# A change to a kernel

A Trainium2 kernel in raw Bass for eight cores. Each change is traced through the code before it is run; then its result is given, and at the end why.

## The inputs

From the reference program:

~~~python
D_MODEL = 1024
BATCH = 8
SEQ = 4096
DEPTH = 1
POOL_WIDTH = D_MODEL // 2
POOL_WINDOWS = (2, 4, 8, 16)
POOL_GROUPS = len(POOL_WINDOWS)
POOL_GROUP_DIM = POOL_WIDTH // POOL_GROUPS
HEAD_DIM = 64
ATTN_WIDTH = D_MODEL - POOL_WIDTH
ATTN_HEADS = ATTN_WIDTH // HEAD_DIM
MIX_WIDTH = POOL_WIDTH + ATTN_WIDTH
MOBA_BLOCK = 256
MOBA_TOPK = 3
Q_CHUNK = 128
ROPE_THETA = 10000.0
MEM_LEN = 256
XATTN_HEADS = 4
XATTN_HEAD_DIM = D_MODEL // XATTN_HEADS
D_FF = 2816
CONV_WIDTH = 3
EPS = 1e-6
def setup_inputs(seed: int = 0) -> dict:
    key = jax.random.key(seed)
    ks = jax.random.split(key, 24)
    f32 = jnp.float32
    def nrm(k, shape, scale):
        return jax.random.normal(k, shape, f32) * scale
    def gain(k, shape):
        return 1.0 + 0.1 * jax.random.normal(k, shape, f32)
    L = DEPTH
    return {
        'x': jax.random.normal(ks[0], (BATCH, SEQ, D_MODEL), f32),
        'mem': jax.random.normal(ks[1], (BATCH, MEM_LEN, D_MODEL), f32),
        'norm_mix_g': gain(ks[2], (L, D_MODEL)),
        'w_in': nrm(ks[3], (L, D_MODEL, POOL_WIDTH + 3 * ATTN_WIDTH), D_MODEL ** -0.5),
        'pool_w': nrm(ks[4], (L, POOL_GROUPS, POOL_GROUP_DIM, POOL_GROUP_DIM), POOL_GROUP_DIM ** -0.5),
        'pool_scale': gain(ks[5], (L, POOL_WIDTH)),
        'q_norm_g': gain(ks[6], (L, HEAD_DIM)),
        'k_norm_g': gain(ks[7], (L, HEAD_DIM)),
        'w_out': nrm(ks[8], (L, MIX_WIDTH, D_MODEL), MIX_WIDTH ** -0.5),
        'norm_xattn_g': gain(ks[9], (L, D_MODEL)),
        'norm_mem_g': gain(ks[10], (L, D_MODEL)),
        'w_xq': nrm(ks[11], (L, D_MODEL, D_MODEL), D_MODEL ** -0.5),
        'w_xkv': nrm(ks[12], (L, D_MODEL, 2 * D_MODEL), D_MODEL ** -0.5),
        'xq_norm_g': gain(ks[13], (L, XATTN_HEAD_DIM)),
        'xk_norm_g': gain(ks[14], (L, XATTN_HEAD_DIM)),
        'w_xo': nrm(ks[15], (L, D_MODEL, D_MODEL), D_MODEL ** -0.5),
        'norm_ffn_g': gain(ks[16], (L, D_MODEL)),
        'w_up': nrm(ks[17], (L, D_MODEL, 2 * D_FF), D_MODEL ** -0.5),
        'conv_w': nrm(ks[18], (L, CONV_WIDTH, 2 * D_FF), CONV_WIDTH ** -0.5),
        'conv_b': nrm(ks[19], (L, 2 * D_FF), 0.01),
        'w_down': nrm(ks[20], (L, D_FF, D_MODEL), D_FF ** -0.5),
    }
~~~

## The kernel

This version passes the check below. Parts that the changes do not touch are left out, as marked.

~~~python
from contextlib import ExitStack
import numpy as np
import concourse.bass as bass
import concourse.mybir as mybir
from concourse.bass_utils import run_bass_kernel_spmd
F32 = mybir.dt.float32
BF16 = mybir.dt.bfloat16
AF = mybir.ActivationFunctionType
ALU = mybir.AluOpType
P = 128
T = 512
NT = 8
S = 4096
D = 1024
KC = 8
# ... lines 16 to 22 left out
V_GMIX, V_GX, V_GMEM, V_GFFN, V_PSC, V_QG, V_KG, V_XQG, V_XKG, V_CW, V_CB, NV = 0, 8, 16, 24, 32, 36, 37, 38, 40, 42, 174, 218
# ... lines 24 to 32 left out
UNITS = [8 * (2 * a + 4) for a in range(NT)]
UNIT0 = [sum(UNITS[:a]) for a in range(NT + 1)]
MIXER = {0: ("u", 0), 3: ("pw", 0), 4: ("u", 1), 9: ("pw", 1), 10: ("u", 2), 17: ("pw", 2), 18: ("u", 3), 26: ("pw", 3)}
def ring_entries(i):
    mixer = [MIXER[k] for k in sorted(MIXER)] if i + 1 < NT else []
# ... lines 38 to 40 left out
    for n in range(2 * NC):
        if i + 1 < NT and n in MIXER:
# ... lines 43 to 45 left out
ENTRIES = [len(ring_entries(i)) for i in range(-1, NT)]
ENTRY0 = {i: sum(ENTRIES[:i + 1]) for i in range(-1, NT + 1)}
PIECES = {"u": (0, 4, 8), "gate": (0, 4, 8), "val": (0, 4, 8), "pw": (0, 1), "down": (0, 6, 12, 17, 22)}
def together(i):
    a = i + 1
    units = attention_units(a) if a < NT else []
    squares = list(range(KC)) if a + 1 < NT else []
# ... lines 53 to 65 left out
    def unit(m):
        if m >= 3 and m - 3 in begins:
            values(m - 3)
        order.append(("scores", m))
        if m >= 2 and m - 2 not in begins:
            values(m - 2)
    def values(m):
        order.append(("values", m))
        kind, h, kt = units[m]
        if kind == "single" and kt == 4 * a + 3:
            order.append(("end", h))
            if h % 2:
                later.extend([("rec", h - 1), ("rec", h), ("mix", h // 2)])
    for n, (e, k0, k1) in enumerate(pieces):
# ... lines 80 to 84 left out
        if m == len(units) and done < 0:
            if units:
                values(m - 2)
                values(m - 1)
# ... lines 89 to 117 left out
    if done < 0 and units:
        values(m - 2)
        values(m - 1)
    order += later
    order += [("square", c) for c in squares]
    if a + 1 < NT:
        order.append(("squares", 0))
    return units, entries, order
def build_program():
# ... lines 127 to 133 left out
    w_qk = din("w_qk", [8, P, 1024])
# ... lines 135 to 159 left out
    XT = sb("XT", [P, KC, T], F32)
    XS = sb("XS", [P, 4, T], F32)
    OST = sb("OST", [P, 2, T], F32)
    HT = sb("HT", [P, KC, T], BF16)
# ... lines 164 to 167 left out
    R_N = sb("R_N", [P, T], F32)
    R_1 = sb("R_1", [P, T], F32)
    SQX = sb("SQX", [P, 2, T], BF16)
    ACC = sb("ACC", [P, T], F32)
# ... lines 172 to 224 left out
    def vcol(c):
        return VEC[:, c:c + 1]
    def sem(name):
        return es.enter_context(nc.semaphore(name))
    ld_sp, ld_cb, ld_pool, ld_mem, ld_cos, ld_sin, st_k = (
        sem(n) for n in ("ld_sp", "ld_cb", "ld_pool", "ld_mem", "ld_cos", "ld_sin", "st_k"))
    ld_x = [sem(f"ld_x{c}") for c in range(KC)]
    st_y = [sem(f"st_y{s}") for s in range(2)]
    ld_xs = [sem(f"ld_xs{s}") for s in range(4)]
    ld_k = [sem(f"ld_k{s}") for s in range(2)]
    ld_w = [sem(f"ld_w{s}") for s in range(SLOTS)]
    st_w = [sem(f"st_w{s}") for s in range(SLOTS)]
    pe_sm, pe_mk, pe_mv, pe_s1, pe_qk, pe_sa, pe_rot, pe_gate, pe_v, pe_bias, pe_u, pe_pw, pe_s, pe_o = (
        sem(n) for n in ("pe_sm", "pe_mk", "pe_mv", "pe_s1", "pe_qk", "pe_sa", "pe_rot", "pe_gate", "pe_v", "pe_bias",
                         "pe_u", "pe_pw", "pe_s", "pe_o"))
    pe_wo, pe_ss, pe_xq, pe_sx, pe_xs, pe_xd, pe_xo, pe_xw, pe_up, pe_dn = (
        sem(n) for n in ("pe_wo", "pe_ss", "pe_xq", "pe_sx", "pe_xs", "pe_xd", "pe_xo", "pe_xw", "pe_up", "pe_dn"))
    a_sm, a_rm, a_s1, a_rn1, a_sa, a_r2, a_xsb, a_v, a_bias, a_pt = (
        sem(n) for n in ("a_sm", "a_rm", "a_s1", "a_rn1", "a_sa", "a_r2", "a_xsb", "a_v", "a_bias", "a_pt"))
    a_ss, a_rn, a_sx, a_xr2, a_xpt, a_rden, a_conv, a_tanh = (
        sem(n) for n in ("a_ss", "a_rn", "a_sx", "a_xr2", "a_xpt", "a_rden", "a_conv", "a_tanh"))
    v_init, v_mh, v_mk, v_mv, v_ht1, v_t1, v_t2, v_fin, v_km, v_g, v_bb, v_pl, v_end, v_mix, a_end = (
        sem(n) for n in ("v_init", "v_mh", "v_mk", "v_mv", "v_ht1", "v_t1", "v_t2", "v_fin", "v_km", "v_g", "v_bb",
# ... lines 248 to 254 stand in the diff
        what = (key[0], key[2]) if len(key) == 3 else None
        again = what in kept
        place = None
        n = len(loads)
        if what and not again:
            place = kept[what] = len(kept)
            stores[n % SLOTS] += 1
        first[key] = n
        cols = src.shape[1]
        loads.append((kept_d[kept[what], :, 0:cols] if again else src, done, count, place, stores[n % SLOTS]))
    for i in range(-1, NT):
        a = i + 1
        if i >= 0:
# ... lines 268 to 279 stand in the diff
        if i < 0:
            for j in range(4):
                weight(("xkv", 4 + j), w_xkv[4 + j], pe_mv, 2 * j + 2)
        if i >= 0:
            for j in range(4):
                weight(("xo", i, j), w_xo[j], pe_xw, 8 * i + 2 * j + 2)
        for kind, g in ring_entries(i):
            if kind == "u":
                weight(("u", a, g), w_u[g], pe_u, 4 * a + g + 1)
            if kind == "gate":
                weight(("up", i, g), w_up[g], pe_up, 44 * i + 2 * g + 2)
            if kind == "down":
                for half in range(2):
                    weight(("down", i, 2 * g + half), w_dn[2 * g + half], pe_dn, 16 * i + 2 * g + half + 1)
    def w_slot(n):
        cols = loads[n][0].shape[1]
        return WR[:, n % SLOTS, 0:cols]
    def mask_no(a):
        return max(a - 2, 0)
    def sp_program(sp):
        sp.dma_start(out=VEC[:], in_=vecs_d).then_inc(ld_sp, 16)
        def stage(a, n):
            if n >= 4:
                if n < 12:
                    sp.wait_ge(g_sq, 8 * (a - 1) + n - 3)
                else:
                    sp.wait_ge(v_ht1, 8 * a + n - 11)
            elif a > 1:
# ... lines 308 to 314 left out
        def residual(i, oc):
            sp.dma_start(out=XT[:, oc, :], in_=xT[:, oc, i * T:(i + 1) * T]).then_inc(ld_x[oc], 16)
# ... lines 317 to 319 left out
        for i in range(-1, NT):
            a = i + 1
            if a < NT:
# ... lines 323 to 341 left out
            if a + 1 < NT:
# ... lines 343 to 345 left out
            for what, m in order:
# ... lines 347 to 351 left out
                elif what == "square":
                    stage(a + 1, m + 4)
                elif what == "empty" and entries[m][0] == "down":
                    oc = entries[m][1]
                    sp.wait_ge(v_empty, ENTRY0[i] + m + 1)
                    if i + 1 < NT:
                        residual(i + 1, oc)
                    sp.dma_start(out=yT[:, oc, i * T:(i + 1) * T], in_=OST[:, oc % 2, :]).then_inc(st_y[oc % 2], 16)
        for s in range(2):
            sp.wait_ge(st_y[s], 16 * 4 * NT)
    def pool_program(pool):
        pool.dma_start(out=CB[:], in_=cst_d).then_inc(ld_cb, 16)
        own_n = [0]
        def own(ins):
            ins.then_inc(g_own, 1)
            own_n[0] += 1
        def own_wait():
            pool.wait_ge(g_own, own_n[0])
        def load(n):
            if n >= len(loads):
                return
            if n >= SLOTS:
                _, done, count, place, upto = loads[n - SLOTS]
                pool.wait_ge(done, count)
                if place is not None:
                    pool.wait_ge(st_w[n % SLOTS], 16 * upto)
            pool.dma_start(out=w_slot(n), in_=loads[n][0]).then_inc(ld_w[n % SLOTS], 16)
        def store(n):
            if n < len(loads) and loads[n][3] is not None:
                pool.wait_ge(ld_w[n % SLOTS], 16 * (n // SLOTS + 1))
                pool.dma_start(out=kept_d[loads[n][3], :, 0:loads[n][0].shape[1]], in_=w_slot(n)).then_inc(st_w[n % SLOTS], 16)
# ... lines 383 to 388 stand in the diff
        def middle(i):
            a, main, ahead = i + 1, i >= 0, i + 1 < NT
            if main:
                for j in range(4):
                    refill("out", i, j)
# ... lines 394 to 411 stand in the diff
                rope_add(a, 7)
                refill("v", a, 1)
            if not main:
                for j in range(4):
                    refill("xkv", 4 + j)
# ... lines 417 to 422 stand in the diff
                pool.wait_ge(v_empty, ENTRY0[i] + ring_entries(i).index(("u", g)) + 1)
                own(pool.tensor_copy(UB[:, 0:16], UH[:, g, :]))
                own_wait()
            elif s == 1:
                own(pool.tensor_copy(UH[:, g, :], UB[:, 512:528]))
            else:
                n = s - 2
                src = (UB, SA, SBb, SA)[n]
                dst = (SA, SBb, SA, SBb)[n]
                sh, lo = 2 ** n, 2 ** (n + 1) - 1
                if n:
                    own_wait()
                ins = pool.tensor_tensor(dst[:, lo:528], src[:, lo:528], src[:, lo - sh:528 - sh], op=ALU.add)
                if n == g:
                    ins.then_inc(g_sum, 1)
                else:
                    own(ins)
        def square(a, c):
            pool.wait_ge(ld_xs[c % 4], 16 * ((16 * (a - 1) + c) // 4 + 1))
            x = XS[:, c % 4, :]
            if c == 0:
                pool.tensor_tensor(ACC[:], x, x, op=ALU.mult).then_inc(g_sq, 1)
                return
            own(pool.tensor_tensor(x, x, x, op=ALU.mult))
            own_wait()
            pool.wait_ge(g_sq, 8 * (a - 1) + c)
            if c < 7:
                pool.tensor_tensor(ACC[:], ACC[:], x, op=ALU.add).then_inc(g_sq, 1)
# ... lines 451 to 455 left out
            pool.tensor_tensor(SQX[:, 0, :], ACC[:], x, op=ALU.add).then_inc(g_sq, 1)
# ... lines 457 to 463 left out
        for i in range(-1, NT):
# ... lines 465 to 467 left out
            for what, m in order:
                if what == "empty":
                    kind, g = entries[m]
                    if kind == "u":
                        refill("u", a, g)
                    elif kind == "val":
                        refill("up", i, g)
                    elif kind == "down":
                        refill("down", i, 2 * g)
                        refill("down", i, 2 * g + 1)
                elif what == "gated":
                    pool.wait_ge(v_empty, ENTRY0[i] + entries.index(("val", m)) + 1)
                    pool.tensor_tensor(VL[m % 2], GA[m % 2], VL[m % 2], op=ALU.mult).then_inc(g_mul, 1)
                elif what == "sum":
                    sums(i, *m)
                elif what == "square":
                    square(a + 1, m)
    def pe_program(pe):
        pe.wait_ge(ld_cb, 16)
        def weights(*key):
# ... lines 488 to 493 stand in the diff
                               start=(k == 0), stop=(k == KC - 1))
            return mm
        def memory_squares():
            for c in range(KC):
                pe.wait_ge(a_sm, c + 1)
                pe.matmul(PSB[3][:, 0:256], ONES, SQM[:, c % 2, 0:256], start=(c == 0), stop=(c == 7)).then_inc(pe_sm, 1)
        def memory_keys(hd):
            wt = weights("xkv", hd)
            if hd == 0:
                pe.wait_ge(v_mh, 8)
            if hd >= 2:
                pe.wait_ge(v_mk, 2 * (hd - 2) + 2)
            for dc in range(2):
                project(2 * (hd % 2) + dc, wt, dc, HT, cols=256).then_inc(pe_mk, 1)
        def memory_key_squares(hd):
            pe.wait_ge(a_r2, 2 * hd + 7)
            for dc in range(2):
                pe.wait_ge(a_sm, 8 + 2 * hd + dc + 1)
                pe.matmul(PSB[B_SQ][:, 0:256], ONES, SQM[:, dc, 0:256], start=(dc == 0), stop=(dc == 1)).then_inc(pe_sm, 1)
        def memory_values():
            pe.wait_ge(v_mk, 8)
            for g in range(8):
# ... lines 516 to 518 left out
                for k in range(KC):
                    mm = pe.matmul(PSB[g % 4][:, 0:256], HT[:, k, (g % 2) * 128:(g % 2 + 1) * 128], wt[:, k, :],
# ... lines 521 to 528 left out
        def qk_project(a, n):
            wt = weights("qk", a, n)
            if n == 0:
                pe.wait_ge(a_rn1, 2 * a + 1)
                pe.wait_ge(v_ht1, 8 * a + 8)
            elif n == 1:
                pe.wait_ge(v_empty, ENTRY0[a - 1])
            else:
                pe.wait_ge(v_t1, 8 * a + n - 1)
            project(4 + n % 2, wt, 0, HT1).then_inc(pe_qk, 1)
        def qk_squares(a, n, main):
# ... lines 540 to 542 left out
            elif n >= 4 and main:
                pe.wait_ge(a_xr2, 8 * (a - 1) + 2 * (n - 4) + 1)
            elif n >= 4:
# ... lines 546 to 549 left out
        def qk_rotate(a, n):
            pe.wait_ge(a_xsb, 8 * a + n + 1)
            if n:
                pe.wait_ge(v_t2, 8 * a + n)
            pe.matmul(PSB[B_ROT], ROTM, XSB[:, n % 2, :], start=True, stop=True).then_inc(pe_rot, 1)
        def values(a, g, wt):
            s = g % 4
            if g < 2:
                pe.wait_ge(v_t1, 8 * a + 7 + g)
            else:
                pe.wait_ge(a_v, 8 * a + g - 1)
            for k in range(KC):
                mm = pe.matmul(PSB[4 + g % 2][:, 0:256], HT1[:, k, s * 128:(s + 1) * 128], wt[:, k, :], start=(k == 0),
                               stop=(k == KC - 1))
            mm.then_inc(pe_v, 1)
# ... lines 565 to 579 left out
                pe.wait_ge(a_bias, 8 * m + b - 1)
            for hl in range(4):
                h = 4 * (b % 2) + hl
                mm = pe.matmul(PSB[(5, 7)[b % 2]][0:80, hl * 128:(hl + 1) * 128], BB[:, 128 * ((b // 2) % 2) + 16 * h:128 * ((b // 2) % 2) + 16 * h + 80], IDENT,
                               start=True, stop=True)
            mm.then_inc(pe_bias, 1)
        def out_project(i, oc):
            if oc == 0:
                pe.wait_ge(v_mix, 4 * (i + 1))
                pe.wait_ge(a_pt, UNIT0[i + 1])
            if oc >= 3:
                pe.wait_ge(v_xadd, 16 * i + oc - 2)
            project(oc % 3, weights("out", i, oc // 2) if oc % 2 == 0 else
                    w_slot(first["out", i, oc // 2]).rearrange("p (k n) -> p k n", n=256), oc % 2, MIX).then_inc(pe_wo, 1)
        def xq_project(i, hd):
            wt = weights("xq", i, hd)
            if hd >= 2:
                pe.wait_ge(v_xqd, 8 * i + 2 * (hd - 2) + 2)
# ... lines 598 to 604 stand in the diff
        def xq_squares(i, hd, ahead):
            if ahead:
                pe.wait_ge(a_r2, 16 * (i + 1) + 2 * hd + 7)
            elif hd:
                pe.wait_ge(a_xr2, 8 * i + 2 * hd - 1)
            for dc in range(2):
                pe.wait_ge(a_sx, 8 * i + 2 * hd + dc + 1)
                pe.matmul(PSB[B_SQ], ONES, SQX[:, dc, :], start=(dc == 0), stop=(dc == 1)).then_inc(pe_sx, 1)
        def cross_scores(i, hd):
            pe.wait_ge(v_xqd, 8 * i + max(2 * hd + 2, 6))
            if hd:
                pe.wait_ge(a_xpt, 8 * i + 2 * hd)
            for mt in range(2):
                for dc in range(2):
                    mm = pe.matmul(PSB[mt], XK[:, hd * 2 + dc, mt * 128:(mt + 1) * 128], XQ[:, hd * 2 + dc, :],
                                   start=(dc == 0), stop=(dc == 1))
                mm.then_inc(pe_xs, 1)
        def cross_values(i, hd, ahead):
            pe.wait_ge(a_xpt, 8 * i + 2 * hd + 2)
            if hd == 0:
                pe.wait_ge(v_xqd, 8 * i + 8)
                if ahead:
# ... lines 627 to 652 left out
        def middle(i):
            a, main, ahead = i + 1, i >= 0, i + 1 < NT
            if main:
                for oc in range(8):
                    out_project(i, oc)
                    if oc >= 2:
                        added_squares(16 * i, oc - 2, 3)
            if not main:
                memory_squares()
            if ahead:
                qk_project(a, 0)
            if main:
                added_squares(16 * i, 6, 3)
                added_squares(16 * i, 7, 3)
            if ahead:
                qk_project(a, 1)
                qk_squares(a, 0, main)
                qk_rotate(a, 0)
                qk_project(a, 2)
                qk_squares(a, 1, main)
                qk_project(a, 3)
# ... lines 674 to 697 stand in the diff
                cross_scores(i, 1)
            if ahead:
                qk_rotate(a, 7)
                values(a, 2, wt)
                values(a, 3, wt)
            if main:
                cross_values(i, 0, ahead)
                cross_scores(i, 2)
            if ahead:
                wt = weights("v", a, 1)
                values(a, 4, wt)
                values(a, 5, wt)
            if main:
                cross_values(i, 1, ahead)
                cross_scores(i, 3)
            if ahead:
                values(a, 6, wt)
            if main:
                cross_values(i, 2, ahead)
            if ahead:
                values(a, 7, wt)
            if not main:
                memory_values()
            if main:
                cross_values(i, 3, ahead)
                for oc in range(8):
                    xo_project(i, oc)
                    if ahead and a >= 2:
# ... lines 726 to 730 left out
                    if oc >= 2:
                        if oc == 2 and ahead:
                            pe.wait_ge(a_v, 8 * a + 8)
                        added_squares(16 * i + 8, oc - 2, B_O)
        def stretch(i):
# ... lines 736 to 739 left out
            if a < NT:
# ... lines 741 to 747 left out
            for what, m in order:
# ... lines 749 to 771 left out
                elif what == "values":
# ... lines 773 to 777 left out
                    if kt == 0 and h == 0 and main:
                        pe.wait_ge(a_rn, 4 * i + 3)
# ... lines 780 to 790 left out
                elif what == "squares":
                    pe.wait_ge(v_end, 8 * (a + 1))
                    pe.wait_ge(a_end, 8 * (a + 1))
                    pe.wait_ge(g_sq, 8 * (a + 1))
                    pe.matmul(PSB[B_O], ONES, SQX[:, 0, :], start=True, stop=True).then_inc(pe_s1, 1)
                elif what == "mm":
# ... lines 797 to 808 left out
                    elif kind == "pw":
                        pe.wait_ge(v_pl, 4 * a + g + 1)
                        pe.matmul(PSB[bank], PW[:, g, :], PL, start=True, stop=True).then_inc(pe_pw, 1)
                    elif kind == "down":
                        for k in range(k0, k1):
                            if k % 11 == 0:
                                wt = weights("down", i, 2 * g + k // 11)
                            else:
                                wt = w_slot(first["down", i, 2 * g + k // 11]).rearrange("p (k n) -> p k n", n=128)
                            if g == 0 and k >= 18:
                                pe.wait_ge(v_act, NC * i + k + 1)
                            elif g == 0 and k == 0:
                                pe.wait_ge(v_act, NC * i + 18)
                            mm = pe.matmul(PSB[bank], wt[:, k % 11, :], ACTT[:, k, :], start=(k == 0), stop=(k == NC - 1))
                            if k % 11 == 10:
                                mm.then_inc(pe_dn, 1)
                    else:
                        if k0 == 0 and kind == "gate":
                            weights("up", i, g)
                        wt = w_slot(first["up", i, g]).rearrange("p (k n) -> p k n", n=256)
# ... lines 829 to 835 stand in the diff
                        if k1 == KC:
                            mm.then_inc(pe_up, 1)
        for c in range(KC):
            first_norm(c)
        for i in range(-1, NT):
            middle(i)
            if i < 0:
                pe.wait_ge(ld_pool, 16 * 3)
                pe.wait_ge(v_mv, 8)
            stretch(i)
    def act_program(act):
        act.wait_ge(ld_sp, 16)
        act.wait_ge(v_init, 1)
        def inverse_root(dst, acc, mean_of, done, count):
            act.activation(dst, acc, AF.Ln, bias=VEPS, scale=1.0 / mean_of).then_inc(done, 1)
            act.wait_ge(done, count + 1)
            act.activation(dst, dst, AF.Exp, scale=-0.5).then_inc(done, 1)
        def memory_norm():
# ... lines 854 to 859 left out
            inverse_root(R_N[:, 0:256], PSB[3][:, 0:256], float(D), a_rm, 0)
        def memory_key_squares(hd):
            for dc in range(2):
                act.wait_ge(pe_mk, 2 * hd + dc + 1)
                if hd:
                    act.wait_ge(pe_sm, 8 + 2 * (hd - 1) + dc + 1)
                act.activation(SQM[:, dc, 0:256], PSB[2 * (hd % 2) + dc][:, 0:256], AF.Square).then_inc(a_sm, 1)
        def memory_root(hd):
            act.wait_ge(pe_sm, 8 + 2 * hd + 2)
            if hd >= 2:
                act.wait_ge(v_mk, 2 * (hd - 2) + 2)
            inverse_root(R2x[hd % 2][:, 0:256], PSB[B_SQ][:, 0:256], 256.0, a_rm, 2 * hd + 2)
        def first_norm(c):
            act.wait_ge(ld_x[c], 16)
            if c >= 2:
                act.wait_ge(pe_s1, c - 1)
            act.activation(SQX[:, c % 2, :], XT[:, c, :], AF.Square).then_inc(a_s1, 1)
        def added_squares(i, n, oc):
            act.wait_ge(v_xadd, n + oc + 1)
            if n + oc >= 2:
                act.wait_ge(pe_ss, n + oc - 1)
# ... lines 881 to 887 stand in the diff
            if 8 * a + n >= 2:
                act.wait_ge(pe_sa, 8 * a + n - 1)
                act.wait_ge(pe_rot, 8 * a + n - 1)
            act.activation(SQA[:, n % 2, :], PSB[4 + n % 2], AF.Square).then_inc(a_sa, 1)
            act.activation(XSB[:, n % 2, :], PSB[4 + n % 2], AF.Copy, scale=vcol(V_KG if n < 4 else V_QG)).then_inc(a_xsb, 1)
        def qk_root(a, n):
            act.wait_ge(pe_sa, 8 * a + n + 1)
            if n >= 2:
                act.wait_ge(v_fin, 8 * a + n - 1)
            inverse_root(R2s[n % 2], PSB[B_SQ], 64.0, a_r2, 16 * a + 2 * n)
        def values(a, g):
            act.wait_ge(pe_v, 8 * a + g + 1)
            jj, s = g // 4, g % 4
            dst = VA[:, 4 * a + s, 2 * jj:2 * jj + 2, :].rearrange("p c (e d) -> p c e d", e=3)[:, :, 0:3:2, :]
            act.activation(dst, PSB[4 + g % 2][:, 0:256].rearrange("p (c e d) -> p c e d", c=2, e=2),
                           AF.Copy).then_inc(a_v, 1)
        def bias(a, b):
# ... lines 905 to 908 left out
        def xq_squares(i, hd):
            for dc in range(2):
                act.wait_ge(pe_xq, 8 * i + 2 * hd + dc + 1)
                if hd:
                    act.wait_ge(pe_sx, 8 * i + 2 * (hd - 1) + dc + 1)
                elif i + 1 < NT:
                    act.wait_ge(pe_s1, 9 + i)
                act.activation(SQX[:, dc, :], PSB[2 * (hd % 2) + dc], AF.Square).then_inc(a_sx, 1)
        def xq_root(i, hd):
            act.wait_ge(pe_sx, 8 * i + 2 * hd + 2)
            if hd >= 2:
                act.wait_ge(v_xqd, 8 * i + 2 * (hd - 2) + 2)
            inverse_root(R2x[hd % 2], PSB[B_SQ], 256.0, a_xr2, 8 * i + 2 * hd)
        def cross_scores(i, hd):
            for mt in range(2):
                n = 2 * hd + mt
                act.wait_ge(pe_xs, 8 * i + n + 1)
                if hd >= 2:
                    act.wait_ge(pe_xo, 8 * i + 2 * (hd - 2) + 2)
                act.activation(PT[:, n % 4, :], PSB[mt], AF.Exp, scale=1.0 / 16.0).then_inc(a_xpt, 1)
# ... lines 929 to 935 left out
        def middle(i):
            a, main, ahead = i + 1, i >= 0, i + 1 < NT
            if ahead:
# ... lines 939 to 942 left out
            if main:
                for oc in range(8):
                    added_squares(i, 16 * i, oc)
            else:
                memory_norm()
            if ahead:
                if main:
                    act.wait_ge(v_pl, 4 * a)
                    act.wait_ge(v_act, NC * i)
                qk(a, 0)
            if main:
                norm(i, 0, 3)
            if ahead:
                qk(a, 1)
                qk_root(a, 0)
                qk(a, 2)
                qk_root(a, 1)
# ... lines 960 to 980 stand in the diff
                cross_scores(i, 1)
            if ahead:
                values(a, 2)
                values(a, 3)
            if main:
                cross_root(i, 0)
                cross_scores(i, 2)
            if ahead:
                values(a, 4)
                values(a, 5)
            if main:
                cross_root(i, 1)
                cross_scores(i, 3)
            if ahead:
                values(a, 6)
            if main:
                cross_root(i, 2)
            if ahead:
                values(a, 7)
            if main:
                cross_root(i, 3)
                for oc in range(8):
                    if oc >= 4 and ahead and a >= 2:
# ... lines 1004 to 1008 left out
                norm(i, 1, B_O)
        def stretch(i):
# ... lines 1011 to 1013 left out
            if a < NT:
                act.wait_ge(v_fin, 8 * (a + 1))
            for what, m in order:
# ... lines 1017 to 1024 left out
                elif what == "end":
# ... lines 1026 to 1030 left out
                elif what == "empty" and entries[m][0] in ("gate", "val"):
# ... lines 1032 to 1039 left out
                    act.activation(dst, pp, AF.Identity, bias=vcol(V_CB + ch), scale=vcol(V_CW + ch * 3 + 2))
                    act.activation(ZZ[:, ch, :], pp[:, T - 2:T], AF.Copy).then_inc(a_conv, 1)
                elif what == "gated":
# ... lines 1043 to 1048 left out
        for i in range(-1, NT):
            middle(i)
            stretch(i)
    def dve_program(dve):
        own_n = [0]
        def own(ins):
            ins.then_inc(v_own, 1)
            own_n[0] += 1
        def own_wait():
            dve.wait_ge(v_own, own_n[0])
# ... lines 1059 to 1065 left out
        dve.tensor_scalar(VEC[:, V_CW + 66:V_CW + 132], VEC[:, V_CW + 66:V_CW + 132], 0.5, None, op0=ALU.mult)
        dve.tensor_scalar(VEC[:, V_CB + 22:V_CB + 44], VEC[:, V_CB + 22:V_CB + 44], 0.5, None, op0=ALU.mult)
        dve.memset(EPSV[:], EPS).then_inc(v_init, 1)
        dve.wait_ge(v_init, 1)
        def memory_norm():
            dve.wait_ge(a_rm, 2)
            for c in range(KC):
                dve.scalar_tensor_tensor(HT[:, c, 0:256], MTF[:, c, :], vcol(V_GMEM + c), R_N[:, 0:256], op0=ALU.mult,
                                         op1=ALU.mult).then_inc(v_mh, 1)
        def memory_keys(hd):
            dve.wait_ge(a_rm, 2 * hd + 4)
            for dc in range(2):
                dve.scalar_tensor_tensor(XK[:, 2 * hd + dc, :], PSB[2 * (hd % 2) + dc][:, 0:256], vcol(V_XKG + dc),
                                         R2x[hd % 2][:, 0:256], op0=ALU.mult, op1=ALU.mult).then_inc(v_mk, 1)
# ... lines 1080 to 1083 left out
        def first_norm(a, c):
# ... lines 1085 to 1090 left out
            dve.scalar_tensor_tensor(HT1[:, c, :], XS[:, c % 4, :] if a else XT[:, c, :], vcol(V_GMIX + c), R_1[:], op0=ALU.mult,
                                     op1=ALU.mult).then_inc(v_ht1, 1)
        def norm(i, which, chunks):
            for c in chunks:
                if c == 0:
                    dve.wait_ge(a_rn, 4 * i + 2 * which + 2)
                dve.scalar_tensor_tensor(HT[:, c, :], XT[:, c, :], vcol((V_GFFN if which else V_GX) + c), R_N[:],
                                         op0=ALU.mult, op1=ALU.mult).then_inc(v_ht, 1)
        def add(i, which, oc):
            if which == 0:
                dve.wait_ge(ld_x[oc], 16 * (i + 1))
            dve.wait_ge(pe_xw if which else pe_wo, 8 * i + oc + 1)
            dve.tensor_tensor(XT[:, oc, :], PSB[oc % 3], XT[:, oc, :], op=ALU.add).then_inc(v_xadd, 1)
        def t1(a, n):
            if n == 0:
                dve.wait_ge(ld_cos, 16 * (a + 1))
                dve.wait_ge(ld_sin, 16 * (a + 1))
            dve.wait_ge(a_xsb, 8 * a + n + 1)
            if n >= 2:
                dve.wait_ge(v_fin, 8 * a + n - 1)
            dve.scalar_tensor_tensor(T1s[n % 2], PSB[4 + n % 2], vcol(V_KG if n < 4 else V_QG), COS, op0=ALU.mult,
                                     op1=ALU.mult).then_inc(v_t1, 1)
        def t2(a, n):
            dve.wait_ge(pe_rot, 8 * a + n + 1)
            dve.tensor_tensor(T2s[n % 2], PSB[B_ROT], SIN, op=ALU.mult).then_inc(v_t2, 1)
        def fin(a, n):
            T1, R2 = T1s[n % 2], R2s[n % 2]
            dve.wait_ge(g_add, 8 * a + n + 1)
# ... lines 1119 to 1123 left out
            for par in range(2):
                if n < 4:
                    x, z = 256 * par, 256 * par + 256
                    last = dve.scalar_tensor_tensor(KN[:, n, x:z], T1[:, x:z], 1.0, R2[:, x:z], op0=ALU.mult, op1=ALU.mult,
                                                    accum_out=KMF[:, n, par:par + 1])
                else:
                    h, lo, hi = 2 * (n % 4) + par, 64 * par, 64 * par + 64
                    last = dve.tensor_tensor(QTA[0:64, h, :], T1[lo:hi, :], R2[lo:hi, :], op=ALU.mult)
# ... lines 1132 to 1136 left out
        def masks(a, s):
# ... lines 1138 to 1141 left out
            if s == 0:
                dve.wait_ge(pe_gate, 4 * m + 4)
                own(dve.memset(G_, -1e30))
                own_wait()
# ... lines 1146 to 1152 left out
            own(last)
            own_wait()
# ... lines 1155 to 1157 left out
                              op=ALU.is_lt).then_inc(v_bb, 1)
        def xqd(i, hd):
            dve.wait_ge(a_xr2, 8 * i + 2 * hd + 2)
            for dc in range(2):
                dve.scalar_tensor_tensor(XQ[:, 2 * hd + dc, :], PSB[2 * (hd % 2) + dc], vcol(V_XQG + dc), R2x[hd % 2],
                                         op0=ALU.mult, op1=ALU.mult).then_inc(v_xqd, 1)
        def xod(i, hd):
            dve.wait_ge(a_rden, 8 * i + 2 * hd + 2)
            if hd == 0 and i + 1 < NT:
                dve.wait_ge(st_k, 64 * (i + 2))
            for dch in range(2):
                dve.wait_ge(pe_xo, 8 * i + 2 * hd + dch + 1)
                dve.tensor_tensor(XO[:, 2 * hd + dch, :], PSB[(3, 7)[dch]], RDEN, op=ALU.mult).then_inc(v_xod, 1)
        def middle(i):
            a, main, ahead = i + 1, i >= 0, i + 1 < NT
            for c in range(KC):
                if ahead:
                    first_norm(a, c)
# ... lines 1176 to 1189 stand in the diff
            t1(a, 0)
            if main:
                norm(i, 0, (0, 1))
            t1(a, 1)
            t2(a, 0)
            if main:
                norm(i, 0, (2, 3))
# ... lines 1197 to 1214 stand in the diff
                    key_means(a)
            t2(a, 7)
            fin(a, 7)
            if not main:
                memory_values()
            if main:
                for hd in range(4):
                    xod(i, hd)
                for oc in range(8):
# ... lines 1224 to 1230 stand in the diff
            u0, e0 = UNIT0[a], ENTRY0[i]
            def emptied(e):
                kind, g = entries[e]
                pp = PSB[5 + e % 3]
                if kind == "u":
                    dve.wait_ge(pe_u, 4 * a + g + 1)
                    if g:
                        dve.wait_ge(v_pl, 4 * a + g)
                        dve.wait_ge(g_sum, 4 * a + g)
                    dve.tensor_copy(UB[:, 16:528], pp).then_inc(v_empty, 1)
                elif kind == "pw":
                    dve.wait_ge(pe_pw, 4 * a + g + 1)
                    if g == 0 and main:
                        dve.wait_ge(pe_wo, 8 * (i + 1))
                    dve.tensor_scalar(MIX[:, g, :], pp, vcol(V_PSC + g), None, op0=ALU.mult).then_inc(v_empty, 1)
                elif kind == "down":
                    dve.wait_ge(pe_dn, 16 * i + 2 * g + 2)
                    if 8 * i + g >= 2:
                        dve.wait_ge(st_y[g % 2], 16 * (4 * i + g // 2))
                    dve.tensor_tensor(OST[:, g % 2, :], pp, XT[:, g, :], op=ALU.add).then_inc(v_empty, 1)
                else:
# ... lines 1252 to 1255 left out
                    own(dve.scalar_tensor_tensor(A[:, 1:T], pp[:, 0:T - 1], vcol(V_CW + ch * 3 + 1), A[:, 1:T], op0=ALU.mult,
                                                 op1=ALU.add))
                    own_wait()
                    own(dve.scalar_tensor_tensor(A[:, 2:T], pp[:, 0:T - 2], vcol(V_CW + ch * 3), A[:, 2:T], op0=ALU.mult,
# ... lines 1260 to 1263 left out
            def carry():
                cw = VEC[:, V_CW:V_CW + 132].rearrange("p (c j) -> p c j", j=3)
                dve.wait_ge(v_empty, e0 + entries.index(("val", NC - 1)) + 1)
                own(dve.tensor_tensor(ZT[:, 0, :], ZZ[:, :, 0], cw[:, :, 0], op=ALU.mult))
                own(dve.tensor_tensor(ZT[:, 1, :], ZZ[:, :, 1], cw[:, :, 1], op=ALU.mult))
                own_wait()
                own(dve.tensor_tensor(ZC[:, :, 0], ZT[:, 0, :], ZT[:, 1, :], op=ALU.add))
                own(dve.tensor_tensor(ZC[:, :, 1], ZZ[:, :, 1], cw[:, :, 0], op=ALU.mult))
                own_wait()
            def pooled(g):
                w = 2 ** (g + 1)
                src = (SA, SBb, SA, SBb)[g]
                dve.wait_ge(g_sum, 4 * a + g + 1)
                if g:
                    dve.wait_ge(pe_pw, 4 * a + g)
                last = dve.scalar_tensor_tensor(PL, src[:, 16:528], 1.0 / w, UB[:, 16:528], op0=ALU.mult, op1=ALU.subtract)
                if a == 0:
                    own(last)
                    if g == 0:
                        dve.wait_ge(ld_sp, 32)
                    own(dve.tensor_tensor(TMP16, src[:, 16:32], INVC[:, g * 16:(g + 1) * 16], op=ALU.mult))
                    own_wait()
                    last = dve.tensor_tensor(PL[:, 0:16], TMP16, UB[:, 16:32], op=ALU.subtract)
                last.then_inc(v_pl, 1)
            for what, m in order:
                if what == "empty":
                    emptied(m)
                elif what == "act":
                    dve.wait_ge(a_tanh, NC * i + m + 1)
                    dve.wait_ge(g_mul, NC * i + m + 1)
                    dve.scalar_tensor_tensor(ACTT[:, m, :], TH, 1.0, VL[m % 2], op0=ALU.add,
                                             op1=ALU.mult).then_inc(v_act, 1)
                elif what == "pooled":
                    pooled(m)
                elif what == "end":
# ... lines 1299 to 1303 left out
                elif what == "rec":
# ... lines 1305 to 1307 left out
                    own(dve.reciprocal(DN[:, x:z], DN[:, x:z]))
                elif what == "mix":
                    own_wait()
                    dve.wait_ge(v_end, 8 * a + 2 * m + 2)
                    dve.tensor_tensor(MIX[:, 4 + m, :], OC, DN, op=ALU.mult).then_inc(v_mix, 1)
        for i in range(-1, NT):
# ... lines 1314 to 1356 left out
def kernel(x, mem, norm_mix_g, w_in, pool_w, pool_scale, q_norm_g, k_norm_g, w_out,
# ... lines 1358 to 1365 left out
    vecs[:, V_GX:V_GX + 8] = f(norm_xattn_g)[0].reshape(8, P).T
    vecs[:, V_GMEM:V_GMEM + 8] = f(norm_mem_g)[0].reshape(8, P).T
    vecs[:, V_GFFN:V_GFFN + 8] = f(norm_ffn_g)[0].reshape(8, P).T
# ... lines 1369 to 1384 left out
    shared = {
        "w_v": slabs(f(w_in)[0][:, 1536:]), "w_u": thin(f(w_in)[0][:, 0:512]),
        "w_qk": thin(np.concatenate([f(w_in)[0][:, 1024:1536], f(w_in)[0][:, 512:1024]], axis=1)), "w_out": slabs(f(w_out)[0]), "w_xq": slabs(f(w_xq)[0]), "w_xkv": slabs(f(w_xkv)[0]),
# ... lines 1388 to 1399 left out
~~~

## The check

Each version is built for the chip and then run in the instruction-level simulator with its race detector on. The run must end, and the outputs must be finite and agree with the reference within bounds. A version can fail by a data race, a semaphore race, a deadlock, NaN or inf, wrong values, a read of memory that it has not written, or a refusal by the build. The simulator fills memory that was never written with NaN and refuses most reads of bytes that still belong to an earlier tile.

## Change 1, to the kernel above

~~~diff
--- before.py
+++ after.py
@@ -248,7 +248,7 @@
                          "v_pl", "v_end", "v_mix", "a_end"))
     v_xadd, v_ht, v_xqd, v_xod, v_empty, v_act, v_own = (
         sem(n) for n in ("v_xadd", "v_ht", "v_xqd", "v_xod", "v_empty", "v_act", "v_own"))
-    g_add, g_sum, g_mul, g_sq, g_own = (sem(n) for n in ("g_add", "g_sum", "g_mul", "g_sq", "g_own"))
+    g_add, g_sum, g_mul, g_sq, g_ht, g_own = (sem(n) for n in ("g_add", "g_sum", "g_mul", "g_sq", "g_ht", "g_own"))
     loads, first, kept = [], {}, {}
     stores = [0] * SLOTS
     def weight(key, src, done, count):
@@ -268,12 +268,12 @@
             for j in range(4):
                 weight(("out", i, j), w_out[j], pe_wo, 8 * i + 2 * j + 2)
         for n in range(8):
+            if a < NT:
+                weight(("qk", a, n), w_qk[n], pe_qk, 8 * a + n + 1)
             if i >= 0 and n >= 4:
                 weight(("xq", i, n - 4), w_xq[n - 4], pe_xq, 8 * i + 2 * (n - 4) + 2)
             if i < 0 and n >= 4:
                 weight(("xkv", n - 4), w_xkv[n - 4], pe_mk, 2 * (n - 4) + 2)
-            if a < NT:
-                weight(("qk", a, n), w_qk[n], pe_qk, 8 * a + n + 1)
         if a < NT:
             for j in range(2):
                 weight(("v", a, j), w_v[j], pe_v, 8 * a + 4 * j + 4)
@@ -383,6 +383,11 @@
         def refill(*key):
             load(first[key] + SLOTS)
             store(first[key] + 2)
+        def norm(i, which):
+            pool.wait_ge(a_rn, 4 * i + 2 * which + 2)
+            for c in (6, 7):
+                pool.scalar_tensor_tensor(HT[:, c, :], XT[:, c, :], vcol((V_GFFN if which else V_GX) + c), R_N[:],
+                                          op0=ALU.mult, op1=ALU.mult).then_inc(g_ht, 1)
         def rope_add(a, n):
             pool.wait_ge(v_t2, 8 * a + n + 1)
             pool.tensor_tensor(T1s[n % 2], T1s[n % 2], T2s[n % 2], op=ALU.add).then_inc(g_add, 1)
@@ -394,18 +399,20 @@
             for n in range(4):
                 if ahead:
                     refill("qk", a, n)
-                    if n == 2:
-                        rope_add(a, 0)
+                if main and n == 0:
+                    norm(i, 0)
+                if ahead and n == 2:
+                    rope_add(a, 0)
             if ahead:
                 rope_add(a, 1)
             for n in range(4, 8):
+                if ahead:
+                    refill("qk", a, n)
+                    rope_add(a, n - 2)
                 if main:
                     refill("xq", i, n - 4)
                 else:
                     refill("xkv", n - 4)
-                if ahead:
-                    rope_add(a, n - 2)
-                    refill("qk", a, n)
             if ahead:
                 rope_add(a, 6)
                 refill("v", a, 0)
@@ -417,6 +424,7 @@
             if main:
                 for j in range(4):
                     refill("xo", i, j)
+                norm(i, 1)
         def sums(i, g, s):
             a = i + 1
             if s == 0:
@@ -488,6 +496,11 @@
             n = first[key]
             pe.wait_ge(ld_w[n % SLOTS], 16 * (n // SLOTS + 1))
             return w_slot(n).rearrange("p (k n) -> p k n", n=128 if key[0] in ("u", "qk", "down") else 256)
+        def normed(i, which, k):
+            if k < 6:
+                pe.wait_ge(v_ht, 12 * i + 6 * which + k + 1)
+            else:
+                pe.wait_ge(g_ht, 4 * i + 2 * which + k - 5)
         def project(bank, wt, cc, src, k0=0, k1=KC, cols=T):
             for k in range(k0, k1):
                 mm = pe.matmul(PSB[bank][:, 0:cols], wt[:, k, cc * 128:(cc + 1) * 128], src[:, k, 0:cols],
@@ -598,7 +611,7 @@
             for dc in range(2):
                 for k in range(KC):
                     if hd == 0 and dc == 0:
-                        pe.wait_ge(v_ht, 16 * i + k + 1)
+                        normed(i, 0, k)
                     mm = pe.matmul(PSB[2 * (hd % 2) + dc], wt[:, k, dc * 128:(dc + 1) * 128], HT[:, k, :], start=(k == 0),
                                    stop=(k == KC - 1))
                 mm.then_inc(pe_xq, 1)
@@ -674,24 +687,29 @@
                 qk_rotate(a, 1)
                 qk_squares(a, 2, main)
             for hd in range(4):
+                if ahead:
+                    qk_project(a, hd + 4)
+                    qk_rotate(a, hd + 2)
+                if main and hd:
+                    xq_squares(i, hd - 1, ahead)
+                elif hd:
+                    memory_key_squares(hd - 1)
                 if main:
                     xq_project(i, hd)
                 else:
                     memory_keys(hd)
                 if ahead:
-                    qk_rotate(a, hd + 2)
                     qk_squares(a, hd + 3, main)
-                    qk_project(a, hd + 4)
-                if main:
-                    xq_squares(i, hd, ahead)
-                else:
-                    memory_key_squares(hd)
-            if main:
-                cross_scores(i, 0)
             if ahead:
                 qk_rotate(a, 6)
                 wt = weights("v", a, 0)
                 values(a, 0, wt)
+            if main:
+                xq_squares(i, 3, ahead)
+                cross_scores(i, 0)
+            else:
+                memory_key_squares(3)
+            if ahead:
                 values(a, 1, wt)
                 qk_squares(a, 7, main)
             if main:
@@ -829,7 +847,7 @@
                         cc = 0 if kind == "gate" else 1
                         if kind == "gate" and g == 0:
                             for k in range(k0, k1):
-                                pe.wait_ge(v_ht, 16 * i + 8 + k + 1)
+                                normed(i, 1, k)
                                 mm = project(bank, wt, cc, HT, k, k + 1)
                         else:
                             mm = project(bank, wt, cc, HT, k0, k1)
@@ -881,7 +899,8 @@
             act.activation(SQM[:, oc % 2, :], XT[:, oc, :], AF.Square).then_inc(a_ss, 1)
         def norm(i, which, bank):
             act.wait_ge(pe_ss, 16 * i + 8 * which + 8)
-            act.wait_ge(v_ht, 16 * i + 8 * which)
+            act.wait_ge(v_ht, 12 * i + 6 * which)
+            act.wait_ge(g_ht, 4 * i + 2 * which)
             inverse_root(R_N[:], PSB[bank], float(D), a_rn, 4 * i + 2 * which)
         def qk(a, n):
             act.wait_ge(pe_qk, 8 * a + n + 1)
@@ -960,21 +979,26 @@
                 qk(a, 3)
                 qk_root(a, 2)
             for hd in range(4):
+                if ahead:
+                    qk(a, hd + 4)
+                if main and hd:
+                    xq_root(i, hd - 1)
+                elif hd:
+                    memory_root(hd - 1)
                 if main:
                     xq_squares(i, hd)
                 else:
                     memory_key_squares(hd)
                 if ahead:
                     qk_root(a, hd + 3)
-                    qk(a, hd + 4)
-                if main:
-                    xq_root(i, hd)
-                else:
-                    memory_root(hd)
-            if main:
+            if ahead:
+                values(a, 0)
+            if main:
+                xq_root(i, 3)
                 cross_scores(i, 0)
-            if ahead:
-                values(a, 0)
+            else:
+                memory_root(3)
+            if ahead:
                 values(a, 1)
                 qk_root(a, 7)
             if main:
@@ -1176,14 +1200,14 @@
                 if main:
                     add(i, 0, c)
             if not ahead:
-                norm(i, 0, range(8))
+                norm(i, 0, range(6))
                 for hd in range(4):
                     xqd(i, hd)
                 for hd in range(4):
                     xod(i, hd)
                 for oc in range(8):
                     add(i, 1, oc)
-                norm(i, 1, range(8))
+                norm(i, 1, range(6))
                 return
             if not main:
                 memory_norm()
@@ -1197,18 +1221,18 @@
             fin(a, 0)
             t1(a, 2)
             if main:
-                norm(i, 0, (4, 5, 6, 7))
+                norm(i, 0, (4, 5))
             t2(a, 1)
             fin(a, 1)
             t1(a, 3)
             t2(a, 2)
             fin(a, 2)
             for hd in range(4):
+                t1(a, hd + 4)
                 if main:
                     xqd(i, hd)
                 else:
                     memory_keys(hd)
-                t1(a, hd + 4)
                 t2(a, hd + 3)
                 fin(a, hd + 3)
                 if hd == 0:
@@ -1224,7 +1248,7 @@
                     add(i, 1, oc)
                     if a >= 2 and 1 <= oc < 5:
                         masks(a, oc - 1)
-                norm(i, 1, range(8))
+                norm(i, 1, range(6))
         def stretch(i):
             a, main = i + 1, i >= 0
             units, entries, order = together(i)
~~~

### Trace

1. Hunks in order.
 - New semaphore `g_ht`.
 - Load list: `("qk",a,n)` is now listed before `xq`/`xkv` n-4.
 - Pool gets `norm(i, which)` for HT chunks 6 and 7, reading XT, VEC and R_N.
 - Pool `middle`: `norm(i,0)` after refill qk 0; for n=4..7 the order is now refill qk, `rope_add(n-2)`, refill xq/xkv; `norm(i,1)` at the end.
 - PE: `normed` replaces the v_ht waits in `xq_project` and the first gate.
 - PE head loop: project, rotate, squares of head hd-1, xq or memory keys, qk squares; head 3's squares move after `values(a,0)`.
 - Act: `norm` waits on both counters, and the loop is reordered to match.
 - DVE: norms cover six chunks, and `t1(a, hd+4)` precedes `xqd`/`memory_keys`.

2. Counter arithmetic. DVE increments v_ht by 2+2+2 for which=0 and by `range(6)` for which=1, so 12 per i. With not ahead (i=7) it is 6+6. Pool gives g_ht 2+2=4 per i. For i=0, which=1, k=5, `12 * i + 6 * which + k + 1` is 12; for k=7, `4 * i + 2 * which + k - 5` is 4. For i=7, which=0, k=6 the wait is 29, after 28 from seven trips. These agree. Whether an omitted line also waits on v_ht cannot be seen.

3. New Pool operands. XT, R_N, VEC and HT are all SBUF tensors (HT feeds matmuls as src), so no PSUM is touched. The Trainium skill's GPSIMD page denies that engine PSUM; it does not say whether this engine accepts `scalar_tensor_tensor`. The operand form copies the DVE call, with a [P,1] scalar. Some build risk stays open.

4. Are the bytes ready when Pool reads them? `pool.wait_ge(a_rn, 4i+2)`: a_rn follows Act's `pe_ss` 16i+8, which follows a_ss of all eight chunks, each behind v_xadd. So XT 6 and 7 are written. R_N is complete because the Exp is the second a_rn increment. VEC was loaded before Act passed `act.wait_ge(ld_sp, 16)`; columns V_GX and V_GFFN are not among those DVE scales at the start.

5. May Pool overwrite HT, and who overwrites its inputs?
 - norm(i,0): the earlier readers are the up matmuls of stretch i-1, or memory keys/values. They precede the pe_ss matmuls on PE, and the tensor-engine page states matmuls complete in program order.
 - norm(i,1): xq_project is likewise ahead of the second pe_ss group.
 - R_N is rewritten only after `act.wait_ge(g_ht, 4 * i + 2 * which)`: for i=1, which=0 this is 4, all Pool readers so far.
 - XT chunk 6 is next written by `add(i,1,6)` behind pe_xw, and PE got there only through xq_project's k=7 wait.
 - After norm(i,1), `residual` waits on the down piece's v_empty, behind gate 0, which waited for g_ht 4i+4.

6. Can Pool's early block at `norm(i,0)` starve anyone? It needs pe_ss 16i+8. PE reaches that through out_project and `qk_project(a,0)`, before `qk_project(a,1)`. Pool has already passed refill qk 0, and its load runs SLOTS entries ahead. Act's `qk(a,0)` before its norm needs only pe_qk 8a+1 and prior v_pl, v_act, pe_sa and pe_rot. `rope_add(a,0)` is wanted first by DVE `fin(a,0)`, later than a_rn. No cycle. At the end, norm(i,1) follows the xo refills, and the gates wanting it come after.

7. Load order. Listed: qk0..3, qk4, xq0, qk5, xq1, ..., v. Pool refills in exactly that order, and `load(first+SLOTS)`, `store(first+2)` stay monotone. For i=-1, qk4, xkv0, ... matches; for i=7 only xq. PE consumes qk4, xq0 in the same order.

8. Head loop, main, hd=0. PE `qk_project(a,4)` writes bank 4 after v_t1 8a+3, so t1(2) is done, which itself waited for a_xsb 8a+3 behind Act's square and copy. rotate(2) needs v_t2 8a+2, given before the loop. Act qk(4) needs pe_sa 8a+3 (squares 2, before the loop) and pe_rot 8a+3 (just done). DVE t1(4) needs v_fin 8a+3: fin(2) wants g_add 3, and Pool's rope_add(2) follows only refill qk4, pe_qk 8a+5. Met. xq_project(0), then squares(3), then root(3).

9. hd=1. PE project(5) needs v_t1 8a+4; xq_squares(0) needs a_r2 16a+7, the first increment of root(3), and a_sx 8i+2, both from Act's hd=0. squares(4) needs a_xr2 8i+1. Act at hd=1 does qk(5) (pe_sa 8a+4, pe_rot 8a+4, met), then xq_root(0). DVE's xqd(0) gets a_xr2 8i+2, then t2(3). Could fin(3) stall? rope_add(3) follows refill xq0 (pe_xq 8i+2) and qk5 (pe_qk 8a+6), both done.

10. hd=2 and 3. rotate(4) needs v_t2 8a+4, after xqd(0), released by PE's own hd=1 squares through Act. xq_project(2) reuses banks 0 and 1 after v_xqd 8i+2. project(7) needs v_t1 8a+6: t1(5) needs v_fin 8a+4, met. xq_squares(2) needs a_r2 16a+11 from root(5). xq_project(3) needs v_xqd 8i+4. Nothing waits on a later instruction of its own chain.

11. Tail. rotate(6) needs v_t2 8a+6, after xqd(2), fed by Act's xq_root(2) in hd=3. values(0) writes bank 4 after v_t1 8a+7. Act root(6) needs pe_sa 8a+7 and v_fin 8a+5, then values(0), then xq_root(3). PE's xq_squares(3) needs a_r2 16a+13, before Act's values(0). cross_scores(0) needs v_xqd 8i+6, so banks 0 and 1 are free. values(1) wants t1(7), which needs v_fin 8a+6; DVE runs fin(5) before it. squares(7) wants a_xr2 8i+7, given. B_SQ still alternates qk3, x0, qk4, ..., x3, qk7, each behind the previous root's first increment.

12. i=-1. The same shape with memory squares: Act at hd waits for pe_sm of hd-1, issued by PE before memory_keys(hd). memory_keys(2) needs v_mk 2, from a_rm 4 at Act's hd=1. memory_key_squares(3) needs a_r2 13, and memory_values then gets v_mk 8. The qk_squares wait for this branch is in omitted lines; the B_SQ order is unchanged.

13. Weighing. No cycle or missing edge was found. The riskiest new access is Pool writing HT 6 and 7 while PE and Act share R_N, XT and HT; `pe.wait_ge(g_ht, 4 * i + 2 * which + k - 5)` and Act's `g_ht` wait close it. The residue is engine support for the new Pool instruction and unseen v_ht users. The forecast is that the check should pass.

Verdict before the run: it passes the check (chance of passing: 83 in 100).

### Result

The version was refused by the build.

~~~text
ValueError: I-886: Engine Pool is invalid for TensorScalarPtr instruction. Must be DVE. A scalar_tensor_tensor runs only on the Vector engine (DVE), and the compiler refuses the program. Use nc.vector.scalar_tensor_tensor
  line 1341, in build_program: pool_program(nc.gpsimd)
  line 474, in pool_program: middle(i)
  line 403, in middle: norm(i, 0)
  line 389, in norm: pool.scalar_tensor_tensor(HT[:, c, :], XT[:, c, :], vcol((V_GFFN if which else V_GX) + c), R_N[:],
~~~

## Trying a fix

Step 3 left engine support open, and the build settles it. Line 389 in `norm`, reached from line 403 in `middle`, issues `pool.scalar_tensor_tensor`; I-886 says that this TensorScalarPtr instruction must run on DVE. The change copied the DVE call to Pool. `norm(i, 1)` uses the same helper. The repair must keep chunks 6 and 7 on Pool and still apply their gains. Pool already runs `tensor_tensor` from float32 operands into bfloat16 `SQX`, so it can form `XT * R_N` in one such instruction. The only printed readers of these normalised chunks are `xq_project` and the gate and value matmuls, so the gains of rows 768 to 1023 can be folded into `w_xq` and `w_up`.

~~~diff
--- before.py
+++ after.py
@@ -387,6 +387,5 @@
             pool.wait_ge(a_rn, 4 * i + 2 * which + 2)
             for c in (6, 7):
-                pool.scalar_tensor_tensor(HT[:, c, :], XT[:, c, :], vcol((V_GFFN if which else V_GX) + c), R_N[:],
-                                          op0=ALU.mult, op1=ALU.mult).then_inc(g_ht, 1)
+                pool.tensor_tensor(HT[:, c, :], XT[:, c, :], R_N[:], op=ALU.mult).then_inc(g_ht, 1)
         def rope_add(a, n):
             pool.wait_ge(v_t2, 8 * a + n + 1)
@@ -1391,4 +1390,10 @@
     vecs[:, V_GMEM:V_GMEM + 8] = f(norm_mem_g)[0].reshape(8, P).T
     vecs[:, V_GFFN:V_GFFN + 8] = f(norm_ffn_g)[0].reshape(8, P).T
+    row_gx = np.ones((D, 1), np.float32)
+    row_gx[6 * P:, 0] = f(norm_xattn_g)[0][6 * P:]
+    row_gf = np.ones((D, 1), np.float32)
+    row_gf[6 * P:, 0] = f(norm_ffn_g)[0][6 * P:]
+    w_xq = f(w_xq) * row_gx
+    w_up = f(w_up) * row_gf
     vecs[:, V_PSC:V_PSC + 4] = f(pool_scale)[0].reshape(4, P).T
     vecs[:, V_QG] = np.tile(f(q_norm_g)[0], 2)
~~~

The refused instruction is gone, and its replacement is a form that Pool already runs. Each input row's gain moves from `HT` to the matching weight row, so the products agree up to rounding; chunks 0 to 5 keep their gains on DVE. Semaphore counts and SBUF space do not change. The new risk is that the left-out preparation of `w_up` does not use this name, or that the refusal hid an ordering fault. Neither seems likely. Chance of passing: 82 in 100.

The patched version passed the check.

The patched version passed, so both Pool norms are accepted and the values stay within bounds; it was not run on a chip. The patch cures the fault and keeps chunks 6 and 7 on Pool. It gives up applying the gains of these two chunks in the kernel: rows 768 to 1023 of `w_xq` and `w_up` now carry them. That `w_up` is prepared from this name was a guess at left-out lines. The passing run agrees with it, but did not test that hunk alone.

## Why change 1 failed

A `scalar_tensor_tensor` runs only on the Vector engine; the rule comes from the build's message. Before the change, the `norm` that writes `HT` stood only in the DVE program (the `norm` of the Scalar engine computes `R_N`), where `range(8)` and `(4, 5, 6, 7)` covered chunks 6 and 7, and the Pool compute calls printed were `tensor_tensor` and `tensor_copy`. The refusal falls while the program is being built, so no semaphore value or buffer decides it.

On a chip. The build refuses this version, so no program exists and nothing reaches a chip.

The trace in hindsight. Step 3 reached the faulty line but did not settle whether Pool takes the instruction. It leaned on "The operand form copies the DVE call" and left "Some build risk stays open". The form of the operands was checked, the engine of the opcode was not. The printed code gave a warning: `dve.scalar_tensor_tensor` appears many times, while the printed Pool calls before the change never use it. That is a sign rather than proof; the explicit rule comes from the message.

Step 13 named the shared `HT`, `XT` and `R_N` as the riskiest access and treated engine support as residue, although a refusal by the build is met before any ordering question. Its forecast of a pass was wrong for that reason. The counter sums of step 2 recount correctly (12 and 4 per i; 29 after 28 at i=7). The no-deadlock argument for the reordering agrees with the patched version, which keeps that reordering and every wait of the change, and passed the check.

To carry over. When a change moves an operation from the Vector engine to GpSimd, check first that GpSimd accepts that very instruction: `scalar_tensor_tensor` is Vector-only, and legal operands do not settle it.
